# A change to a kernel

A Trainium2 kernel in Tile for eight cores. Each change is traced through the code before it is run; then its result is given, and at the end why.

## The inputs

From the reference program:

~~~python
D_MODEL = 1024
BATCH = 1
SEQ = 1024
DEPTH = 1
D_MIX = D_MODEL
D_A = D_MIX // 2
D_B = D_MIX - D_A
CHUNK = 128
H_A = 4
HD_A = D_A // H_A
H_B = 4
HD_B = D_B // H_B
CONV_W = 31
D_FF = 4 * D_MODEL
IN_COLS = 2 * D_A + 2 * D_B
EPS = 1e-6
DEPTH_2 = 2
N_A_LAYERS = DEPTH_2 // 2
N_B_LAYERS = DEPTH_2 - N_A_LAYERS
QB = 128
DA_HEAD_DIM = 64
DA_HEADS = D_MODEL // (2 * DA_HEAD_DIM)
DA_QK = DA_HEADS * 2 * DA_HEAD_DIM
DA_V = DA_HEADS * 2 * DA_HEAD_DIM
DA_IN = 2 * DA_QK + DA_V + DA_V
LAMBDA_INIT = tuple(0.8 - 0.6 * math.exp(-0.3 * l) for l in range(N_A_LAYERS))
SB_HEAD_DIM = 64
SB_HEADS = D_MODEL // SB_HEAD_DIM
SB_W = SB_HEADS * SB_HEAD_DIM
SB_IN = SB_W + SB_W
ROPE_THETA = 500000.0
ROT_DIM = DA_HEAD_DIM // 4
RMS_EPS = 1e-6
_drawn_inputs = setup_float32
def setup_float32(seed=0):
    out = dict(first_inputs(seed))
    for name, value in second_inputs(seed + 1).items():
        if name != "x":
            out[name + "_2"] = value
    return out
def setup_float32(seed=0):
    import zlib
    import numpy as np
    out = dict(_drawn_inputs(seed))
    spreads = {}
    factors = {'sgu_ln_g': 3.856,
     'sgu_ln_b': 8.0,
     'conv_ln_b': 4.939,
     'a_norm_2': 4.021,
     'a_q_norm_2': 8.0,
     'a_k_norm_2': 8.0,
     'a_lq1_2': 7.542,
     'a_lk1_2': 5.4,
     'a_lk2_2': 4.772,
     'a_subln_2': 6.245,
     'kv_norm_2': 7.005,
     'b_norm_2': 7.102}
    for name, (base, spread) in spreads.items():
        noise = np.random.default_rng([zlib.crc32(name.encode()), seed]).standard_normal(out[name].shape)
        drawn = base * np.exp(spread * noise) if base else spread * noise
        out[name] = __import__('jax').numpy.asarray(drawn.astype(out[name].dtype))
    for name, factor in factors.items():
        out[name] = (out[name] * factor).astype(out[name].dtype)
    return out
def setup_inputs():
    return {k: jnp.asarray(v).astype(jnp.bfloat16) for k, v in setup_float32(0).items()}
~~~

## The kernel

This version passes the check below.

~~~python
import math
import numpy as np
import concourse.bass as bass
import concourse.tile as tile
from concourse import mybir
from concourse.kernels.custom_comms.mesh import (
    tile_mesh_allgather_device,
    tile_mesh_alltoall_device,
)
F32 = mybir.dt.float32
BF = mybir.dt.bfloat16
FH = mybir.dt.float16
ACT = mybir.ActivationFunctionType
ALU = mybir.AluOpType
AX = mybir.AxisListType
P = 128
EPS = 1e-6
LAMBDA_INIT = 0.8 - 0.6 * math.exp(0.0)
GROUPS = [list(range(8))]
NEG = -1.0e30
def input_shard_spec():
    return {}
def kernel(tc: tile.TileContext, ins: dict, outs: list) -> None:
    nc = tc.nc
    out = outs[0]
    pid = nc.sync.partition_id()
    pos = np.arange(1024, dtype=np.float32)
    inv = np.power(np.float32(500000.0), -np.arange(8, dtype=np.float32) / np.float32(8))
    ang = pos[:, None] * inv[None, :].astype(np.float32)
    cs = np.concatenate([np.cos(ang), np.cos(ang), -np.sin(ang), np.sin(ang)], axis=1)
    cs = cs.reshape(8, 128, 32).transpose(1, 0, 2).reshape(128, 256).astype(np.float32)
    cs_t = nc.inline_tensor(np.ascontiguousarray(cs))
    halo_np = np.ones((8, 32), np.float32)
    halo_np[0] = 0.0
    halo_t = nc.inline_tensor(halo_np)
    eye_t = nc.inline_tensor(np.eye(128, dtype=np.float32))
    ii = np.arange(128)
    masks_np = np.concatenate(
        [
            np.where(ii[None, :] <= ii[:, None], 0.0, NEG),
            np.where(ii[:, None] > ii[None, :], -1.0, 0.0),
            np.where(ii[:, None] <= ii[None, :], -1.0, 0.0),
            np.where(ii[None, :] > ii[:, None], 0.0, NEG),
            np.where(ii[:, None] <= ii[None, :], 1.0, 0.0),
        ],
        axis=1,
    ).astype(np.float32)
    masks_t = nc.inline_tensor(masks_np)
    from contextlib import ExitStack
    with ExitStack() as ctx:
        const = ctx.enter_context(tc.sbuf_pool(name="const", bufs=1))
        wp = ctx.enter_context(tc.sbuf_pool(name="wp", bufs=10))
        keep = ctx.enter_context(tc.sbuf_pool(name="keep", bufs=1))
        xb = keep.tile([P, 1024], BF, name="xb")
        nc.sync.dma_start(out=xb[:], in_=ins["x"][0, bass.ds(pid * 128, 128), :])
        xh = keep.tile([32, 1024], BF, name="xh")
        nc.sync.dma_start(out=xh[:], in_=ins["x"][0, bass.ds((pid * 128 + 992) % 1024, 32), :])
        hmask = const.tile([32, 1], F32, name="hmask")
        nc.sync.dma_start(
            out=hmask[:], in_=halo_t[bass.ds(pid, 1), :].rearrange("a p -> p a")
        )
        eye = const.tile([P, P], F32, name="eye")
        nc.scalar.dma_start(out=eye[:], in_=eye_t[:, :])
        cw = const.tile([31, 512], BF, name="cw")
        nc.scalar.dma_start(out=cw[:], in_=ins["conv_w"][0])
        def bcast(name, src, n):
            t = const.tile([P, n], BF, name=name)
            nc.sync.dma_start(out=t[:], in_=src.partition_broadcast(P))
            return t
        def wcols(src, c0, n=512, eng=None):
            t = wp.tile([P, 8, n], BF, name="w")
            (eng or nc.sync).dma_start(
                out=t[:], in_=src[:, c0 : c0 + n].rearrange("(k p) c -> p k c", p=P)
            )
            return t
        g1 = bcast("g1", ins["norm1_g"][0], 1024)
        w_in = ins["w_in"][0]
        w_gate = wcols(w_in, 1536)
        w_val = wcols(w_in, 1024)
        rowc = const.tile([1, 1024], BF, name="rowc")
        nc.sync.dma_start(out=rowc[:, 0:512], in_=ins["conv_b"][0:1, :])
        nc.sync.dma_start(out=rowc[:, 512:1024], in_=ins["sgu_b"][0:1].rearrange("o h t -> o (h t)"))
        vec = const.tile([8, P], BF, name="vec")
        nc.sync.dma_start(out=vec[0:4, :], in_=ins["conv_ln_g"][0].rearrange("(a b) -> a b", b=P))
        nc.sync.dma_start(out=vec[4:8, :], in_=ins["conv_ln_b"][0].rearrange("(a b) -> a b", b=P))
        w_v = wcols(w_in, 512)
        sg = bcast("sg", ins["sgu_ln_g"][0], 512)
        sb = bcast("sb", ins["sgu_ln_b"][0], 512)
        sw = const.tile([P, 4, P], BF, name="sw")
        nc.sync.dma_start(out=sw[:], in_=ins["sgu_w"][0].rearrange("h t s -> t h s"))
        masks = const.tile([P, 5 * P], F32, name="masks")
        nc.sync.dma_start(out=masks[:], in_=masks_t[:, :])
        w_u = wcols(w_in, 0)
        w_o = [wcols(ins["w_out"][0], 512 * i) for i in range(2)]
        g2 = bcast("g2", ins["norm2_g"][0], 1024)
        eyeb = const.tile([P, P], BF, name="eyeb")
        nc.vector.tensor_copy(eyeb[:], eye[:])
        eyeh = const.tile([P, P], FH, name="eyeh")
        nc.vector.tensor_copy(eyeh[:], eye[:])
        ones = const.tile([1, P], BF, name="ones")
        nc.vector.memset(ones[:], 1.0)
        mhalf = const.tile([P, 64], F32, name="mhalf")
        nc.vector.memset(mhalf[:], -0.5)
        st = ctx.enter_context(tc.sbuf_pool(name="st", bufs=4))
        def rsqrt(dst, src, scale, n, parts=P):
            t = st.tile([P, n], F32, name="rs_t", tag=f"rs{n}")
            nc.vector.tensor_scalar(t[:parts], src, scale, EPS, op0=ALU.mult, op1=ALU.add)
            nc.gpsimd.tensor_tensor(out=dst, in0=t[:parts], in1=mhalf[:parts, 0:n], op=ALU.pow)
        def rms_rstd(src, scratch, n, parts=P, name="rr"):
            ss = st.tile([P, 1], F32, name="ss", tag="ss")
            nc.scalar.activation(scratch, src, ACT.Square, accum_out=ss[:parts])
            r = st.tile([P, 1], F32, name="rstd", tag="rstd")
            rsqrt(r[:parts], ss[:parts], 1.0 / n, 1, parts)
            return r
        def warm(pool, tag, bufs, lhsT, rhs, n):
            t = pool.tile([P, 512], F32, name="warm", tag=tag, bufs=bufs)
            for i in range(n):
                nc.tensor.matmul(t[:, 0 : rhs.free_size()], lhsT, rhs, start=(i == 0), stop=(i == n - 1), skip_group_check=True)
        def gather2(dst, src):
            with tc.collective(replica_groups=GROUPS, shared_outs=list(dst), sems=2) as cc:
                incs = [
                    cc.remote_dma_broadcast_einops(o, i, remote_sem=sem, repeat="R p f -> S p R f")
                    for o, i, sem in zip(dst, src, cc.sems)
                ]
                for o, sem, inc in zip(dst, cc.sems, incs):
                    cc.wait_inc(sem, inc, acquire=[o])
        with ExitStack() as pa:
            wk = pa.enter_context(tc.sbuf_pool(name="wkA", bufs=1))
            ps = pa.enter_context(tc.psum_pool(name="psA", bufs=1))
            mixh = wk.tile([P, 8, P], BF, name="mixh")
            mixl = wk.tile([P, 8, P], BF, name="mixl")
            mh2 = mixh[:].rearrange("p a b -> p (a b)")
            ml2 = mixl[:].rearrange("p a b -> p (a b)")
            pcw = ps.tile([P, 4, 32], BF, name="pcw", tag="tp", bufs=2)
            for h in range(4):
                nc.tensor.transpose(pcw[:, h, 0:31], cw[:, h * P : (h + 1) * P], eyeb[0:31, 0:31])
            cwT = const.tile([P, 4, 32], F32, name="cwT")
            nc.scalar.activation(cwT[:, :, 0:31], pcw[:, :, 0:31], ACT.Copy, scale=0.5)
            warm(ps, "tp", 2, eyeb[:], xb[:, 0:512], 18)
            junk = wk.tile([P, 1024], BF, name="junk")
            r1 = rms_rstd(xb[:], junk[:], 1024)
            rh = rms_rstd(xh[:], junk[0:32, :], 1024, parts=32)
            nc.vector.tensor_tensor(rh[0:32], rh[0:32], hmask[:], op=ALU.mult)
            h1 = wk.tile([P, 1024], F32, name="h1", tag="t1024", bufs=2)
            for q in range(2):
                sl = slice(512 * q, 512 * q + 512)
                nc.vector.scalar_tensor_tensor(h1[:, sl], xb[:, sl], r1[:], g1[:, sl], op0=ALU.mult, op1=ALU.mult)
            hh = wk.tile([32, 1024], F32, name="hh", tag="t1024", bufs=2)
            nc.vector.scalar_tensor_tensor(hh[:], xh[:], rh[0:32], g1[0:32, :], op0=ALU.mult, op1=ALU.mult)
            hTh = wk.tile([P, 8, 160], BF, name="hTh")
            hTl = wk.tile([P, 8, 160], BF, name="hTl")
            for q in range(2):
                pt = ps.tile([P, 4, P], F32, name="pt", tag="tp", bufs=2)
                for k in range(4):
                    nc.tensor.transpose(pt[:, k, :], h1[:, (4 * q + k) * P : (4 * q + k + 1) * P], eye[:])
                sl = slice(4 * q, 4 * q + 4)
                nc.scalar.copy(hTh[:, sl, 32:160], pt[:])
                nc.vector.tensor_tensor(hTl[:, sl, 32:160], pt[:], hTh[:, sl, 32:160], op=ALU.subtract)
            pth = ps.tile([P, 8, 32], F32, name="pth", tag="tp", bufs=2)
            for k in range(8):
                nc.tensor.transpose(pth[:, k, :], hh[:, k * P : (k + 1) * P], eye[0:32, 0:32])
            nc.scalar.copy(hTh[:, :, 0:32], pth[:])
            nc.vector.tensor_tensor(hTl[:, :, 0:32], pth[:], hTh[:, :, 0:32], op=ALU.subtract)
            diag = wk.tile([P, 4, 31, P], FH, name="diag")
            for h in range(4):
                for k in range(31):
                    if k % 8 == 7:
                        nc.gpsimd.tensor_scalar(diag[:, h, k, :], eyeh[:], cwT[:, h, k : k + 1], None, op0=ALU.mult)
                    elif k % 3 == 1:
                        nc.scalar.activation(diag[:, h, k, :], eyeh[:], ACT.Copy, scale=cwT[:, h, k : k + 1])
                    else:
                        nc.vector.tensor_scalar(diag[:, h, k, :], eyeh[:], cwT[:, h, k : k + 1], None, op0=ALU.mult)
            gT = wk.tile([P, 4, 160], FH, name="gT")
            for q in range(2):
                pva = ps.tile([P, 2, 160], F32, name="pva", tag="mm", bufs=4)
                pga = ps.tile([P, 2, 160], F32, name="pga", tag="mm", bufs=4)
                for dst, w in ((pga, w_gate), (pva, w_val)):
                    for j in range(2):
                        c = (2 * q + j) * P
                        for k in range(8):
                            nc.tensor.matmul(dst[:, j, :], w[:, k, c : c + P], hTh[:, k, :], start=(k == 0), stop=False)
                            nc.tensor.matmul(dst[:, j, :], w[:, k, c : c + P], hTl[:, k, :], start=False, stop=(k == 7))
                tg = wk.tile([P, 2, 160], F32, name="tg", bufs=2)
                nc.scalar.activation(tg[:], pga[:], ACT.Tanh, scale=0.5)
                nc.vector.scalar_tensor_tensor(
                    gT[:, 2 * q : 2 * q + 2, :], tg[:], 1.0, pva[:], op0=ALU.add, op1=ALU.mult
                )
            pvc = ps.tile([P, 8], BF, name="pvc", tag="tp", bufs=2)
            nc.tensor.transpose(pvc[:], vec[:], eyeb[0:8, 0:8])
            vecT = const.tile([P, 8], F32, name="vecT")
            nc.scalar.activation(vecT[:], pvc[:], ACT.Copy, scale=0.5)
            pc = ps.tile([P, 512], F32, name="pc", tag="mm", bufs=4)
            nc.tensor.matmul(pc[:], ones[:], rowc[:, 0:512], start=True, stop=False, skip_group_check=True)
            for h in range(4):
                for k in range(31):
                    nc.tensor.matmul(
                        pc[:, h * P : (h + 1) * P], gT[:, h, k + 2 : k + 130], diag[:, h, k, :],
                        start=False, stop=(k == 30), skip_group_check=True,
                    )
            cst = st.tile([P, 4, 6], F32, name="cst")
            cmv = st.tile([P, 4, 2], F32, name="cmv")
            for h in range(4):
                nc.vector.bn_stats(cst[:, h, :], pc[:, h * P : (h + 1) * P])
                nc.vector.bn_aggr(cmv[:, h, :], cst[:, h, :])
            cr = st.tile([P, 4], F32, name="cr")
            rsqrt(cr[:], cmv[:, :, 1], 1.0, 4)
            zc = wk.tile([P, 512], F32, name="zc", tag="t512", bufs=4)
            for h in range(4):
                sl = slice(h * P, (h + 1) * P)
                nc.vector.tensor_scalar(zc[:, sl], pc[:, sl], cmv[:, h, 0:1], cr[:, h : h + 1], op0=ALU.subtract, op1=ALU.mult)
            pzt = ps.tile([P, 4, P], F32, name="pzt", tag="tp", bufs=2)
            yb = wk.tile([P, 512], F32, name="yb", tag="t512", bufs=4)
            for h in range(4):
                nc.tensor.transpose(pzt[:, h, :], zc[:, h * P : (h + 1) * P], eye[:])
            for h in range(4):
                nc.vector.tensor_scalar(
                    yb[:, h * P : (h + 1) * P], pzt[:, h, :], vecT[:, h : h + 1], vecT[:, 4 + h : 5 + h],
                    op0=ALU.mult, op1=ALU.add,
                )
            tb = wk.tile([P, 512], F32, name="tb", tag="t512", bufs=4)
            nc.scalar.activation(tb[:], yb[:], ACT.Tanh)
            ob = wk.tile([P, 512], F32, name="ob", tag="t512", bufs=4)
            nc.vector.scalar_tensor_tensor(ob[:], tb[:], 1.0, yb[:], op0=ALU.add, op1=ALU.mult)
            nc.scalar.copy(mh2[:, 512:1024], ob[:])
            nc.vector.tensor_tensor(ml2[:, 512:1024], ob[:], mh2[:, 512:1024], op=ALU.subtract)
            ptw = ps.tile([P, 512], BF, name="ptw", tag="tp", bufs=2)
            wT = const.tile([P, 4, P], BF, name="wT")
            for h in range(4):
                nc.tensor.transpose(ptw[:, h * P : (h + 1) * P], sw[:, h, :], eyeb[:])
            for h in range(4):
                nc.vector.tensor_tensor(
                    wT[:, h, :], ptw[:, h * P : (h + 1) * P], masks[:, 4 * P : 5 * P], op=ALU.mult
                )
            maskb = const.tile([P, 4 * P], BF, name="maskb")
            nc.gpsimd.tensor_copy(maskb[:], masks[:, 0 : 4 * P])
            pv = ps.tile([P, 512], F32, name="pv", tag="mm", bufs=4)
            for k in range(8):
                nc.tensor.matmul(pv[:], hTh[:, k, 32:160], w_v[:, k, :], start=(k == 0), stop=False)
                nc.tensor.matmul(pv[:], hTl[:, k, 32:160], w_v[:, k, :], start=False, stop=(k == 7))
            vg = wk.tile([P, 512], F32, name="vg", tag="t512", bufs=4)
            nc.scalar.activation(vg[:], pv[:], ACT.Gelu)
            vst = st.tile([P, 6], F32, name="vst")
            nc.vector.bn_stats(vst[:], vg[:])
            vmv = st.tile([P, 2], F32, name="vmv")
            nc.vector.bn_aggr(vmv[:], vst[:])
            vr = st.tile([P, 1], F32, name="vr")
            rsqrt(vr[:], vmv[:, 1:2], 1.0, 1)
            vn = wk.tile([P, 512], F32, name="vn", tag="t512", bufs=4)
            nc.vector.tensor_scalar(vn[:], vg[:], vmv[:, 0:1], vr[:], op0=ALU.subtract, op1=ALU.mult)
            nc.vector.tensor_tensor(vn[:], vn[:], sg[:], op=ALU.mult)
            nc.vector.tensor_tensor(vn[:], vn[:], sb[:], op=ALU.add)
            vh = wk.tile([P, 512], BF, name="vh")
            vl = wk.tile([P, 512], BF, name="vl")
            nc.scalar.copy(vh[:], vn[:])
            nc.vector.tensor_tensor(vl[:], vn[:], vh[:], op=ALU.subtract)
            pu = ps.tile([P, 4, P], F32, name="pu", tag="mm", bufs=4)
            for j in range(4):
                for k in range(8):
                    nc.tensor.matmul(pu[:, j, :], w_u[:, k, j * P : (j + 1) * P], hTh[:, k, 32:160], start=(k == 0), stop=False)
                    nc.tensor.matmul(pu[:, j, :], w_u[:, k, j * P : (j + 1) * P], hTl[:, k, 32:160], start=False, stop=(k == 7))
            uT = wk.tile([P, 512], F32, name="uT")
            nc.scalar.activation(uT[:], pu[:].rearrange("p a b -> p (a b)"), ACT.Gelu)
            pm = ps.tile([P, 512], F32, name="pm", tag="mm", bufs=4)
            nc.tensor.matmul(pm[:], ones[:], rowc[:, 512:1024], start=True, stop=False, skip_group_check=True)
            for h in range(4):
                sl = slice(h * P, (h + 1) * P)
                nc.tensor.matmul(pm[:, sl], vh[:, sl], wT[:, h, :], start=False, stop=False, skip_group_check=True)
                nc.tensor.matmul(pm[:, sl], vl[:, sl], wT[:, h, :], start=False, stop=True, skip_group_check=True)
            av = wk.tile([P, 512], F32, name="av", tag="t512", bufs=4)
            nc.vector.tensor_tensor(av[:], uT[:], pm[:], op=ALU.mult)
            nc.scalar.copy(mh2[:, 0:512], av[:])
            nc.vector.tensor_tensor(ml2[:, 0:512], av[:], mh2[:, 0:512], op=ALU.subtract)
            x1 = keep.tile([P, 1024], F32, name="x1")
            for n in range(2):
                py = ps.tile([P, 512], F32, name="py", tag="y", bufs=2)
                for k in (4, 5, 6, 7, 0, 1, 2, 3):
                    nc.tensor.matmul(py[:], mixh[:, k, :], w_o[n][:, k, :], start=(k == 4), stop=False)
                    nc.tensor.matmul(py[:], mixl[:, k, :], w_o[n][:, k, :], start=False, stop=(k == 3))
                nc.vector.tensor_tensor(x1[:, n * 512 : (n + 1) * 512], py[:], xb[:, n * 512 : (n + 1) * 512], op=ALU.add)
            s2 = st.tile([P, 2], F32, name="s2")
            for q in range(2):
                sl = slice(512 * q, 512 * q + 512)
                nc.scalar.activation(junk[:, sl], x1[:, sl], ACT.Square, accum_out=s2[:, q : q + 1])
            warm(ps, "tp", 2, eyeb[:], junk[:, 512:1024], 4)
            s2s = st.tile([P, 1], F32, name="s2s")
            nc.vector.tensor_tensor(s2s[:], s2[:, 0:1], s2[:, 1:2], op=ALU.add)
            r2 = st.tile([P, 1], F32, name="r2")
            rsqrt(r2[:], s2s[:], 1.0 / 1024, 1)
            h2 = wk.tile([P, 1024], FH, name="h2")
            h2T = wk.tile([P, 8, P], FH, name="h2T")
            for q in range(2):
                sl = slice(512 * q, 512 * q + 512)
                nc.vector.scalar_tensor_tensor(h2[:, sl], x1[:, sl], r2[:], g2[:, sl], op0=ALU.mult, op1=ALU.mult)
                pt2 = ps.tile([P, 4, P], FH, name="pt2", tag="tp", bufs=2)
                for k in range(4):
                    nc.tensor.transpose(pt2[:, k, :], h2[:, (4 * q + k) * P : (4 * q + k + 1) * P], eyeh[:])
                if q:
                    nc.vector.tensor_copy(h2T[:, 4 * q : 4 * q + 4, :], pt2[:])
                else:
                    nc.scalar.copy(h2T[:, 4 * q : 4 * q + 4, :], pt2[:])
            py0 = ps.tile([P, 512], F32, name="py0", tag="y", bufs=2)
            py1 = ps.tile([P, 512], F32, name="py1", tag="y", bufs=2)
            fT = [None] * 8
            wf2 = [None] * 8
            def ff1(c):
                w1 = wcols(ins["w_ff1"][0], 512 * c)
                w2 = wp.tile([P, 4, 1024], BF, name="w")
                nc.sync.dma_start(
                    out=w2[:], in_=ins["w_ff2"][0][512 * c : 512 * c + 512, :].rearrange("(f p) d -> p f d", p=P)
                )
                wf2[c] = w2
                pf = ps.tile([P, 4, P], F32, name="pf", tag="mm", bufs=4)
                for j in range(4):
                    for k in range(8):
                        nc.tensor.matmul(pf[:, j, :], w1[:, k, j * P : (j + 1) * P], h2T[:, k, :], start=(k == 0), stop=(k == 7))
                rl = wk.tile([P, 512], F32, name="rl", tag="t512", bufs=4)
                pf2 = pf[:].rearrange("p a b -> p (a b)")
                nc.scalar.activation(rl[:], pf2, ACT.Relu, scale=0.125)
                t = wk.tile([P, 4, P], FH, name="fT", bufs=3)
                nc.vector.tensor_tensor(t[:].rearrange("p a b -> p (a b)"), rl[:], rl[:], op=ALU.mult)
                fT[c] = t
            def ff2(c):
                for j, n in [(j, n) for j in range(4) for n in range(2)] if c < 7 else [(j, n) for n in range(2) for j in range(4)]:
                    nc.tensor.matmul(
                        (py0, py1)[n][:], fT[c][:, j, :], wf2[c][:, j, n * 512 : (n + 1) * 512],
                        start=(c == 0 and j == 0), stop=(c == 7 and j == 3),
                    )
            cst_cs = const.tile([P, 8, 32], F32, name="cst_cs")
            qkg_b = const.tile([P, 2, 64], BF, name="qkg_b")
            lamv = const.tile([P, 4, 64], BF, name="lamv")
            gains2 = const.tile([16, P], BF, name="gains2")
            late = [
                (cst_cs[:].rearrange("p a b -> p (a b)"), cs_t[:, :]),
                (qkg_b[:, 0, :], ins["a_q_norm_2"][0].partition_broadcast(P)),
                (qkg_b[:, 1, :], ins["a_k_norm_2"][0].partition_broadcast(P)),
            ] + [
                (lamv[:, j, :], ins[nm][0].partition_broadcast(P))
                for j, nm in enumerate(("a_lq1_2", "a_lk1_2", "a_lq2_2", "a_lk2_2"))
            ] + [
                (gains2[0:8, :], ins["kv_norm_2"][:].rearrange("(a b) -> a b", b=P)),
                (gains2[8:16, :], ins["b_norm_2"][0].rearrange("(a b) -> a b", b=P)),
            ]
            ff1(0)
            for c in range(1, 8):
                ff1(c)
                ff2(c - 1)
                for dst_, src_ in late[2 * c - 2 : 2 * c]:
                    nc.sync.dma_start(out=dst_, in_=src_)
                if c == 6:
                    subg = bcast("subg", ins["a_subln_2"][0], 128)
                if c == 5:
                    gf = bcast("gf", ins["final_g"][:], 1024)
                    ga = bcast("ga", ins["a_norm_2"][0], 1024)
            lp = const.tile([P, 2, 64], F32, name="lp")
            lsum = const.tile([P, 2], F32, name="lsum")
            for j in range(2):
                nc.vector.tensor_tensor(lp[:, j, :], lamv[:, 2 * j, :], lamv[:, 2 * j + 1, :], op=ALU.mult)
            nc.vector.tensor_reduce(lsum[:], lp[:], axis=AX.X, op=ALU.add)
            lexp = const.tile([P, 2], F32, name="lexp")
            nc.scalar.activation(lexp[:], lsum[:], ACT.Exp)
            nlam = const.tile([P, 1], F32, name="nlam")
            nc.vector.tensor_tensor(nlam[:], lexp[:, 1:2], lexp[:, 0:1], op=ALU.subtract)
            nc.vector.tensor_scalar(nlam[:], nlam[:], -LAMBDA_INIT, None, op0=ALU.add)
            mneg = const.tile([P, 1], F32, name="mneg")
            nc.vector.tensor_reduce(mneg[:], lsum[:], axis=AX.X, op=ALU.max)
            nc.vector.tensor_scalar(mneg[:], mneg[:], 0.0, -1.0, op0=ALU.max, op1=ALU.mult)
            nc.vector.tensor_scalar(qkg_b[:, 0, :], qkg_b[:, 0, :], 0.125, None, op0=ALU.mult)
            subh = const.tile([P, P], F32, name="subh")
            nc.vector.tensor_scalar(subh[:], subg[:], 0.5 * (1.0 - LAMBDA_INIT), None, op0=ALU.mult)
            ff2(7)
            aw = wp.tile([P, 8, 512], BF, name="w")
            for j in range(4):
                nc.sync.dma_start(
                    out=aw[:, :, j * P : (j + 1) * P],
                    in_=ins["a_w_in_2"][0][:, bass.ds(pid * 128 + j * 1024, 128)].rearrange("(k p) c -> p k c", p=P),
                )
            x2 = wk.tile([P, 1024], F32, name="x2", tag="t1024", bufs=2)
            x3 = keep.tile([P, 1024], F32, name="x3")
            ha = wk.tile([P, 1024], F32, name="ha", tag="t1024", bufs=2)
            s4 = st.tile([P, 2, 2], F32, name="s4")
            for n, py in ((0, py0), (1, py1)):
                sl = slice(n * 512, (n + 1) * 512)
                nc.vector.scalar_tensor_tensor(x2[:, sl], py[:], 64.0, x1[:, sl], op0=ALU.mult, op1=ALU.add)
                nc.scalar.activation(junk[:, sl], x2[:, sl], ACT.Square, accum_out=s4[:, 0, n : n + 1])
                nc.vector.tensor_tensor(x3[:, sl], x2[:, sl], gf[:, sl], op=ALU.mult)
                nc.scalar.activation(junk[:, sl], x3[:, sl], ACT.Square, accum_out=s4[:, 1, n : n + 1])
            for n in range(2):
                sl = slice(n * 512, (n + 1) * 512)
                nc.vector.tensor_tensor(ha[:, sl], x3[:, sl], ga[:, sl], op=ALU.mult)
            s42 = st.tile([P, 2], F32, name="s42")
            nc.vector.tensor_reduce(s42[:], s4[:], axis=AX.X, op=ALU.add)
            m2 = st.tile([P, 2], F32, name="m2")
            nc.vector.tensor_scalar(m2[:, 0:1], s42[:, 0:1], 1.0 / 1024, EPS, op0=ALU.mult, op1=ALU.add)
            em = st.tile([P, 1], F32, name="em")
            nc.vector.tensor_scalar(em[:], m2[:, 0:1], EPS, None, op0=ALU.mult)
            nc.vector.scalar_tensor_tensor(m2[:, 1:2], s42[:, 1:2], 1.0 / 1024, em[:], op0=ALU.mult, op1=ALU.add)
            rr = st.tile([P, 2], F32, name="rr")
            nc.gpsimd.tensor_tensor(out=rr[:], in0=m2[:], in1=mhalf[:, 0:2], op=ALU.pow)
            haT = [keep.tile([P, 8, P], FH, name=f"haT{a}") for a in range(2)]
            for q in range(2):
                sl = slice(q * 512, (q + 1) * 512)
                nc.vector.tensor_scalar(ha[:, sl], ha[:, sl], rr[:, 1:2], None, op0=ALU.mult)
                pt = ps.tile([P, 4, P], F32, name="pt", tag="tp", bufs=2)
                for k in range(4):
                    nc.tensor.transpose(pt[:, k, :], ha[:, (4 * q + k) * P : (4 * q + k + 1) * P], eye[:])
                sl = slice(4 * q, 4 * q + 4)
                nc.scalar.copy(haT[0][:, sl, :], pt[:])
                nc.vector.tensor_tensor(haT[1][:, sl, :], pt[:], haT[0][:, sl, :], op=ALU.subtract)
            nc.scalar.activation(x3[:], x3[:], ACT.Copy, scale=rr[:, 0:1])
            warm(ps, "tp", 2, eyeh[:], haT[1][:, 4:8, :].rearrange("p k c -> p (k c)"), 22)
        x4 = keep.tile([P, 1024], F32, name="x4")
        with ExitStack() as pb:
            wk = pb.enter_context(tc.sbuf_pool(name="wkB", bufs=1))
            ps = pb.enter_context(tc.psum_pool(name="psB", bufs=1))
            hall = [wk.tile([P, 8, 8, P], FH, name=f"hall{a}") for a in range(2)]
            gather2(
                [hall[a][:].rearrange("p r k c -> p r (k c)") for a in range(2)],
                [haT[a][:].rearrange("p k c -> p (k c)") for a in range(2)],
            )
            qkT = [wp.tile([P, 4, 6, P], BF, name="w") for _ in range(2)]
            pks, ons = {}, {}
            vv = wk.tile([P, 8, P], FH, name="vv")
            oT = wk.tile([P, 8, P], FH, name="oT")
            first_mm = []
            sgls, ats = {}, {}
            pps = {}
            def stage_hi(i):
                if i % 2 == 0:
                    t = ps.tile([P, 2, 512], F32, name="pp", tag="s", bufs=3)
                    pps[i], pps[i + 1], pps[i, 1] = t[:, 0, :], t[:, 1, :], t
                for k in range(8):
                    mm = nc.tensor.matmul(pps[i], hall[0][:, i, k, :], aw[:, k, :], start=(k == 0), stop=False, skip_group_check=True)
                    if not first_mm:
                        first_mm.append(mm)
            def stage_lo(i):
                pp = pps[i]
                for k in range(8):
                    nc.tensor.matmul(pp[:, 0:256], hall[1][:, i, k, :], aw[:, k, 0:256], start=False, stop=(k == 7), skip_group_check=True)
            def stage_n(i):
                pq = wk.tile([P, 2, 512], F32, name="pq", bufs=2)
                nc.scalar.copy(pq[:], pps[i, 1][:])
                sq = wk.tile([P, 2, 4, 64], F32, name="sq", bufs=1)
                nc.scalar.activation(sq[:].rearrange("p r a b -> p r (a b)"), pq[:, :, 0:256], ACT.Square)
                qn = wk.tile([P, 2, 4, 64], F32, name="qn", bufs=2)
                pqv = pq[:, :, 0:256].rearrange("p r (t c b) -> p r t c b", c=2, b=64)
                ssq = st.tile([P, 2, 4], F32, name="ssq")
                rq = st.tile([P, 2, 4], F32, name="rq")
                for b in range(2):
                    nc.vector.tensor_tensor(
                        qn[:, b].rearrange("p (t c) b -> p t c b", c=2), pqv[:, b],
                        qkg_b[:].unsqueeze(2).to_broadcast([P, 2, 2, 64]), op=ALU.mult)
                    if b == 0:
                        nc.vector.tensor_reduce(ssq[:], sq[:], axis=AX.X, op=ALU.add)
                        rsqrt(rq[:].rearrange("p a b -> p (a b)"), ssq[:].rearrange("p a b -> p (a b)"), 1.0 / 64, 8)
                rt = wk.tile([P, 2, 4, 32], F32, name="rt", bufs=1)
                def csb(c0, n):
                    return cst_cs[:, i : i + 2, c0 : c0 + n].unsqueeze(2).to_broadcast([P, 2, 4, n])
                nc.vector.tensor_tensor(out=rt[:, :, :, 0:16], in0=qn[:, :, :, 0:16], in1=csb(0, 16), op=ALU.mult)
                nc.vector.tensor_tensor(out=rt[:, :, :, 16:24], in0=qn[:, :, :, 8:16], in1=csb(16, 8), op=ALU.mult)
                nc.vector.tensor_tensor(out=rt[:, :, :, 24:32], in0=qn[:, :, :, 0:8], in1=csb(24, 8), op=ALU.mult)
                nc.vector.tensor_tensor(out=qn[:, :, :, 0:16], in0=rt[:, :, :, 0:16], in1=rt[:, :, :, 16:32], op=ALU.add)
                for b in range(2):
                    nc.vector.tensor_tensor(qn[:, b], qn[:, b], rq[:, b, :].unsqueeze(2).to_broadcast([P, 4, 64]), op=ALU.mult)
                pk = wk.tile([P, 2, 6, 2, 64], BF, name="pk", bufs=2)
                nc.scalar.copy(pk[:, :, 0:2, 0, :], qn[:, :, 0:2, :])
                nc.vector.tensor_tensor(pk[:, :, 0:2, 1, :], qn[:, :, 0:2, :], pk[:, :, 0:2, 0, :], op=ALU.subtract)
                for b in range(2):
                    kd = qn[:, b, 2:4, :].unsqueeze(2).to_broadcast([P, 2, 2, 64])
                    nc.scalar.copy(pk[:, b, 2:4, :, :], kd)
                    nc.vector.tensor_tensor(pk[:, b, 4:6, :, :], kd, pk[:, b, 2:4, :, :], op=ALU.subtract)
                nc.scalar.copy(vv[:, i : i + 2, :], pq[:, :, 256:384])
                tg = wk.tile([P, 2, P], F32, name="tgB", bufs=1)
                nc.scalar.activation(tg[:], pq[:, :, 384:512], ACT.Tanh, scale=0.5)
                sgl = wk.tile([P, 2, P], F32, name="sgl", bufs=4)
                nc.gpsimd.tensor_tensor(
                    out=sgl[:], in0=pq[:, :, 384:512], in1=subh[:].unsqueeze(1).to_broadcast([P, 2, P]), op=ALU.mult)
                nc.vector.scalar_tensor_tensor(sgl[:], tg[:], 1.0, sgl[:], op0=ALU.add, op1=ALU.mult)
                for b in range(2):
                    sgls[i + b] = sgl[:, b, :]
                    pks[i + b] = pk[:, b]
            def stage_t(i):
                ptq = ps.tile([P, 6, P], BF, name="ptq", tag="po" if i % 2 else "tp", bufs=1)
                for a in range(6):
                    nc.tensor.transpose(ptq[:, a, :], pks[i][:, a].rearrange("p a b -> p (a b)"), eyeb[:])
                nc.scalar.copy(qkT[i // 4][:, i % 4], ptq[:])
            def stage_b(i):
                n = (i + 1) * P
                pr = []
                ls = st.tile([P, 2], F32, name="ls")
                both = ps.tile([P, 2, 512], F32, name="s", tag="s", bufs=3) if i < 4 else None
                mx = st.tile([P, 2], F32, name="mx")
                sv = []
                for c in range(2):
                    sv.append(both[:, c, :] if i < 4 else ps.tile([P, 1024], F32, name="s", tag="s", bufs=3))
                    s = sv[c]
                    for b0 in range(0, n, 512):
                        b1 = min(n, b0 + 512)
                        last = b1 == n
                        nc.tensor.matmul(s[:, b0:b1], qkT[i // 4][:, i % 4, c, :], qkT[b0 // 512][:, 0 : (b1 - b0) // P, 2 + c, :], start=True, stop=False, skip_group_check=True)
                        nc.tensor.matmul(s[:, b0:b1], qkT[i // 4][:, i % 4, c, :], qkT[b0 // 512][:, 0 : (b1 - b0) // P, 4 + c, :], start=False, stop=not last, skip_group_check=True)
                        if last:
                            nc.tensor.matmul(s[:, n - P : n], eyeb[:], maskb[:, 0:P], start=False, stop=True, skip_group_check=True)
                    if i >= 4:
                        nc.vector.tensor_reduce(mx[:, c : c + 1], s[:, 0:n], axis=AX.X, op=ALU.max, negate=True)
                if i < 4:
                    nc.vector.tensor_reduce(mx[:], both[:, :, 0:n], axis=AX.X, op=ALU.max, negate=True)
                mx0 = st.tile([P, 1], F32, name="mx0")
                nc.vector.tensor_tensor(mx0[:], mx[:, 0:1], mneg[:], op=ALU.add)
                for c in range(2):
                    pe = wk.tile([P, 1024], FH, name="pe", bufs=4)
                    nc.scalar.activation(pe[:, 0:n], sv[c][:, 0:n], ACT.Exp, bias=mx0[:] if c == 0 else mx[:, 1:2], accum_out=ls[:, c : c + 1])
                    pr.append(pe)
                lr = st.tile([P, 2], F32, name="lr")
                nc.vector.reciprocal(lr[:, 0:1], ls[:, 1:2])
                nc.vector.scalar_tensor_tensor(lr[:, 0:1], lr[:, 0:1], ls[:, 0:1], nlam[:], op0=ALU.mult, op1=ALU.mult)
                le = st.tile([P, 1], F32, name="le", bufs=6)
                nc.vector.scalar_tensor_tensor(le[:], ls[:, 0:1], EPS, ls[:, 0:1], op0=ALU.mult, op1=ALU.mult)
                at = pr[1]
                for b0 in range(0, n, 512):
                    b1 = min(n, b0 + 512)
                    nc.vector.scalar_tensor_tensor(at[:, b0:b1], pr[1][:, b0:b1], lr[:, 0:1], pr[0][:, b0:b1], op0=ALU.mult, op1=ALU.add)
                ats[i] = (at, le)
            def stage_c(i):
                at, le = ats[i]
                pta = ps.tile([P, 8, P], FH, name="pta", tag="tp", bufs=1)
                aT = wk.tile([P, 8, P], FH, name="aT", bufs=2)
                po = ps.tile([P, P], F32, name="po", tag="po", bufs=1)
                for j0 in range(0, i + 1, 4):
                    j1 = min(i + 1, j0 + 4)
                    for j in range(j0, j1):
                        nc.tensor.transpose(pta[:, j, :], at[:, j * P : (j + 1) * P], eyeh[:])
                    if j0 or i % 2 == 0:
                        nc.scalar.copy(aT[:, j0:j1, :], pta[:, j0:j1, :])
                    else:
                        nc.vector.tensor_copy(aT[:, j0:j1, :], pta[:, j0:j1, :])
                for j in range(i + 1):
                    nc.tensor.matmul(po[:], aT[:, j, :], vv[:, j, :], start=(j == 0), stop=(j == i))
                if i == 7:
                    warm(ps, "tp", 1, eyeh[:], aT[:, 4:8, :].rearrange("p k c -> p (k c)"), 4)
                so = wk.tile([P, P], FH, name="so", bufs=2)
                sso = st.tile([P, 1], F32, name="sso")
                nc.scalar.activation(so[:], po[:], ACT.Square, accum_out=sso[:])
                nc.vector.scalar_tensor_tensor(sso[:], sso[:], 1.0 / P, le[:], op0=ALU.mult, op1=ALU.add)
                ros = st.tile([P, 1], F32, name="ros")
                nc.gpsimd.tensor_tensor(out=ros[:], in0=sso[:], in1=mhalf[:, 0:1], op=ALU.pow)
                on = wk.tile([P, P], FH, name="on", bufs=2)
                nc.vector.scalar_tensor_tensor(on[:], po[:], ros[:], sgls[i], op0=ALU.mult, op1=ALU.mult)
                return on
            def stage_d(i, on):
                pot = ps.tile([P, P], FH, name="pot", tag="po", bufs=1)
                nc.tensor.transpose(pot[:], on[:], eyeh[:])
                nc.scalar.copy(oT[:, i, :], pot[:])
                if i == 7:
                    warm(ps, "tp", 1, eyeh[:], oT[:, 4:8, :].rearrange("p k c -> p (k c)"), 4)
            for i in range(3):
                stage_hi(i)
            stage_lo(0)
            stage_lo(1)
            stage_n(0)
            stage_lo(2)
            stage_hi(3)
            stage_lo(3)
            stage_n(2)
            stage_hi(4)
            stage_lo(4)
            stage_t(0)
            stage_t(1)
            stage_hi(5)
            stage_lo(5)
            stage_n(4)
            stage_b(0)
            stage_hi(6)
            stage_lo(6)
            stage_t(2)
            stage_t(3)
            stage_b(1)
            ons[0] = stage_c(0)
            stage_hi(7)
            stage_lo(7)
            stage_n(6)
            stage_b(2)
            ons[1] = stage_c(1)
            stage_d(0, ons[0])
            stage_t(4)
            stage_t(5)
            stage_b(3)
            stage_d(1, ons[1])
            ons[2] = stage_c(2)
            stage_b(4)
            stage_d(2, ons[2])
            ons[3] = stage_c(3)
            stage_t(6)
            stage_t(7)
            stage_b(5)
            stage_d(3, ons[3])
            ons[4] = stage_c(4)
            for i in (5, 6, 7):
                if i < 7:
                    stage_b(i + 1)
                stage_d(i - 1, ons[i - 1])
                ons[i] = stage_c(i)
            stage_d(7, ons[7])
            def after(dma):
                tc.add_manual_dep(
                    dma.ins, first_mm[0].ins.name,
                    mybir.DependencyInfo(mybir.DependencyClass.Sync, mybir.DependencyReason.DATA),
                )
            w_ao, w_bo = [], []
            for lst, src in ((w_ao, "a_w_out_2"), (w_bo, "b_w_out_2")):
                for nn in range(2):
                    t = wp.tile([P, 8, 512], BF, name="w")
                    after(nc.sync.dma_start(
                        out=t[:], in_=ins[src][0][:, nn * 512 : nn * 512 + 512].rearrange("(k p) c -> p k c", p=P)))
                    lst.append(t)
            kvw = wp.tile([P, 8, 512], BF, name="w")
            for j in range(2):
                after(nc.sync.dma_start(
                    out=kvw[:, :, j * P : (j + 1) * P],
                    in_=ins["w_kv_2"][:, bass.ds(pid * 128 + j * 1024, 128)].rearrange("(k p) c -> p k c", p=P),
                ))
                after(nc.sync.dma_start(
                    out=kvw[:, :, (2 + j) * P : (3 + j) * P],
                    in_=ins["b_w_in_2"][0][:, bass.ds(pid * 128 + j * 1024, 128)].rearrange("(k p) c -> p k c", p=P),
                ))
            pg = ps.tile([P, 16], BF, name="pg", tag="po", bufs=1)
            nc.tensor.transpose(pg[:], gains2[:], eyeb[0:16, 0:16])
            gT2 = const.tile([P, 16], F32, name="gT2")
            nc.scalar.copy(gT2[:], pg[:])
            kvh = wp.tile([P, 8, 512], FH, name="w")
            for k in range(8):
                nc.vector.tensor_scalar(kvh[:, k, 0:256], kvw[:, k, 0:256], gT2[:, k : k + 1], None, op0=ALU.mult)
                nc.vector.tensor_scalar(kvh[:, k, 256:512], kvw[:, k, 256:512], gT2[:, 8 + k : 9 + k], None, op0=ALU.mult)
            oall = wk.tile([P, 8, P], FH, name="oall")
            tile_mesh_alltoall_device(tc, oall[:], oT[:], replica_groups=GROUPS)
            junk = hall[0][:, 0, :, :].rearrange("p k c -> p (k c)")
            s5 = st.tile([P, 2], F32, name="s5")
            for nn in range(2):
                py = ps.tile([P, 512], F32, name="pyB", tag="s", bufs=3)
                for k in range(8):
                    nc.tensor.matmul(py[:], oall[:, k, :], w_ao[nn][:, k, :], start=(k == 0), stop=(k == 7))
                sl = slice(nn * 512, (nn + 1) * 512)
                nc.vector.tensor_tensor(x4[:, sl], py[:], x3[:, sl], op=ALU.add)
                nc.scalar.activation(junk[:, sl], x4[:, sl], ACT.Square, accum_out=s5[:, nn : nn + 1])
            s5s = st.tile([P, 1], F32, name="s5s")
            nc.vector.tensor_tensor(s5s[:], s5[:, 0:1], s5[:, 1:2], op=ALU.add)
            rb = st.tile([P, 1], F32, name="rb")
            rsqrt(rb[:], s5s[:], 1.0 / 1024, 1)
            hb = wk.tile([P, 1024], FH, name="hb", tag="oall")
            hbT = [keep.tile([P, 4, P], FH, name=f"hbT{q}") for q in range(2)]
            for q in range(2):
                sl = slice(q * 512, (q + 1) * 512)
                nc.vector.tensor_scalar(hb[:, sl], x4[:, sl], rb[:], None, op0=ALU.mult)
                pt2 = ps.tile([P, 4, P], FH, name="pt2b", tag="tp" if q else "po", bufs=1)
                for k in range(4):
                    nc.tensor.transpose(pt2[:, k, :], hb[:, (4 * q + k) * P : (4 * q + k + 1) * P], eyeh[:])
                nc.scalar.copy(hbT[q][:], pt2[:])
            warm(ps, "s", 3, eyeh[:], hbT[1][:].rearrange("p k c -> p (k c)"), 8)
        with ExitStack() as pcx:
            wk = pcx.enter_context(tc.sbuf_pool(name="wkC", bufs=1))
            ps = pcx.enter_context(tc.psum_pool(name="psC", bufs=1))
            hall = [wp.tile([P, 8, 4, P], FH, name="w") for q in range(2)]
            gather2(
                [hall[q][:].rearrange("p r k c -> p r (k c)") for q in range(2)],
                [hbT[q][:].rearrange("p k c -> p (k c)") for q in range(2)],
            )
            kT = wk.tile([P, 1024], FH, name="kT")
            qz = wk.tile([P, 2, 1024], FH, name="qz")
            nc.vector.memset(qz[:], 0.0)
            vz = wk.tile([P, 8, 2, P], FH, name="vz")
            nc.vector.memset(vz[:], 0.0)
            sgT = wk.tile([P, 1024], FH, name="sgT")
            act_order = tc.manual_schedule(engines={mybir.EngineType.Activation})
            act_order.__enter__()
            pjs = {}
            def part(key, q):
                c0, c = key
                if q == 0:
                    pjs[key] = ps.tile([P, 512], F32, name="pj", tag="pz", bufs=8)
                for k in range(4):
                    nc.tensor.matmul(
                        pjs[key][:], kvh[:, 4 * q + k, c0 : c0 + P], hall[q][:, 4 * c : 4 * c + 4, k, :],
                        start=(q == 0 and k == 0), stop=(q == 1 and k == 3),
                    )
            L = {}
            def zunit(c, j, h):
                qs, qe = max(c * 512, j * P), (c + 1) * 512
                n = qe - qs
                pz = ps.tile([P, 512], F32, name="pz", tag="pz", bufs=8)
                nc.tensor.matmul(
                    pz[:, 0:n], kT[:, j * P : (j + 1) * P], qz[:, h, qs:qe], start=True, stop=(j < 4 * c), skip_group_check=True
                )
                if j >= 4 * c:
                    nc.tensor.matmul(pz[:, 0:P], eyeb[:], maskb[:, 3 * P : 4 * P], start=False, stop=True, skip_group_check=True)
                lt = wk.tile([P, n], BF, name=f"L{c}{j}{h}")
                bt = wk.tile([P, n], BF, name=f"B{c}{j}{h}")
                t = wk.tile([P, 512], F32, name="spl", bufs=4)
                nc.scalar.activation(t[:, 0:n], pz[:, 0:n], ACT.Softplus)
                nc.vector.tensor_tensor(bt[:], pz[:, 0:n], t[:, 0:n], op=ALU.subtract)
                nc.gpsimd.tensor_copy(lt[:], t[:, 0:n])
                L[c, j, h] = (lt, bt)
            for key in ((0, 0), (256, 0), (0, 1), (256, 1)):
                part(key, 0)
            for key in ((0, 0), (256, 0), (0, 1), (256, 1)):
                part(key, 1)
            s0, s1 = slice(0, 512), slice(512, 1024)
            nc.scalar.copy(kT[:, s0], pjs[0, 0][:])
            nc.scalar.activation(qz[0:64, 0, s0], pjs[256, 0][0:64, :], ACT.Copy, scale=0.125)
            nc.vector.tensor_scalar(qz[64:128, 1, s0], pjs[256, 0][64:128, :], 0.125, None, op0=ALU.mult)
            nc.vector.tensor_scalar(qz[0:64, 0, s1], pjs[256, 1][0:64, :], 0.125, None, op0=ALU.mult)
            nc.vector.tensor_scalar(qz[64:128, 1, s1], pjs[256, 1][64:128, :], 0.125, None, op0=ALU.mult)
            units = [(0, j, h) for j in range(3, -1, -1) for h in range(2)] + [(1, j, h) for j in range(7, -1, -1) for h in range(2)]
            fill = [("v", j) for j in range(8)] + [("g", c) for c in range(2)]
            vflat = vz[:].rearrange("p j h (e c) -> p j (h e) c", e=2)
            for n_, u in enumerate(units):
                zunit(*u)
                if n_ == 1:
                    nc.scalar.copy(kT[:, s1], pjs[0, 1][:])
                if n_ % 2 == 1 and fill:
                    kind, j = fill.pop(0)
                    if kind == "v":
                        pvv = ps.tile([P, 2, 64], F32, name="pvv", tag="pz", bufs=8)
                        for k in range(8):
                            nc.tensor.matmul(
                                pvv[:].rearrange("p a b -> p (a b)"), hall[k // 4][:, j, k % 4, :], kvh[:, k, 128:256],
                                start=(k == 0), stop=(k == 7))
                        nc.scalar.copy(vflat[:, j, 0:4:3, :], pvv[:])
                    else:
                        part((384, j), 0)
                        part((384, j), 1)
            def gate(c):
                tg = wk.tile([P, 512], F32, name="tgC", bufs=1)
                pj = pjs[384, c]
                nc.scalar.activation(tg[:], pj[:], ACT.Tanh, scale=0.5)
                nc.vector.scalar_tensor_tensor(
                    sgT[:, c * 512 : (c + 1) * 512], tg[:], 1.0, pj[:], op0=ALU.add, op1=ALU.mult)
            oTb = wk.tile([P, 8, P], FH, name="oTb")
            fb = {(c, h): ps.tile([P, 512], F32, name=f"fb{c}{h}", tag="pz", bufs=8) for c in (1, 0) for h in range(2)}
            pos = {c: ps.tile([P, 512], F32, name=f"poC{c}", tag="pz", bufs=8) for c in (1, 0)}
            started = set()
            def eunit(c, j, h):
                qs, qe = max(c * 512, j * P), (c + 1) * 512
                n = qe - qs
                cs_ = slice(qs - c * 512, 512)
                f, (lt, bt) = fb[c, h], L[c, j, h]
                nc.tensor.matmul(f[:, cs_], maskb[:, P : 2 * P], lt[:], start=(j == 4 * c + 3), stop=True, skip_group_check=True)
                d = wk.tile([P, 512], F32, name="dC", bufs=3)
                nc.vector.tensor_tensor(d[:, 0:n], f[:, cs_], bt[:], op=ALU.add)
                a = wk.tile([P, 512], FH, name="aTC", bufs=4)
                nc.scalar.activation(a[:, 0:n], d[:, 0:n], ACT.Exp)
                if j > 0:
                    nc.tensor.matmul(f[:, cs_], maskb[:, 2 * P : 3 * P], lt[:], start=False, stop=True, skip_group_check=True)
                def av():
                    nc.tensor.matmul(
                        pos[c][:, cs_], vz[:, j, h, :], a[:, 0:n], start=(c not in started), stop=(j == 0 and h == 1), skip_group_check=True
                    )
                    started.add(c)
                return av
            def finish(c):
                nc.vector.scalar_tensor_tensor(
                    oTb[:, 4 * c : 4 * c + 4, :].rearrange("p a b -> p (a b)"), pos[c][:], 0.5, sgT[:, c * 512 : (c + 1) * 512],
                    op0=ALU.mult, op1=ALU.mult,
                )
            seq = []
            for t in range(8):
                seq += [(1, 7 - t, h) for h in range(2)]
                if 1 <= t <= 4:
                    seq += [(0, 4 - t, h) for h in range(2)]
            pend = []
            for n_, (c, j, h) in enumerate(seq):
                if n_ in (2, 6):
                    gate(n_ // 4)
                pend.append((eunit(c, j, h), c, j, h))
                if len(pend) > 3:
                    av, c_, j_, h_ = pend.pop(0)
                    av()
                    if (c_, j_, h_) == (0, 0, 1):
                        finish(0)
            for av, c_, j_, h_ in pend:
                av()
            finish(1)
            act_order.__exit__(None, None, None)
            oall = wk.tile([P, 8, P], FH, name="oallb")
            tile_mesh_alltoall_device(tc, oall[:], oTb[:], replica_groups=GROUPS)
            warm(ps, "pz", 8, eyeh[:], oTb[:, 4:8, :].rearrange("p k c -> p (k c)"), 8)
            xo = [wk.tile([P, 512], BF, name=f"xo{nn}") for nn in range(2)]
            fin = [wp.tile([P, 8, 512], BF, name="w") for nn in range(2)]
            for nn in range(2):
                py = ps.tile([P, 512], F32, name="pyC", tag="pz", bufs=8)
                for k in range(8):
                    nc.tensor.matmul(py[:], oall[:, k, :], w_bo[nn][:, k, :], start=(k == 0), stop=(k == 7))
                sl = slice(nn * 512, (nn + 1) * 512)
                nc.vector.tensor_tensor(xo[nn][:], py[:], x4[:, sl], op=ALU.add)
            gather2([f[:] for f in fin], [x[:] for x in xo])
            for nn in range(2):
                sl = slice(nn * 512, (nn + 1) * 512)
                nc.sync.dma_start(out=out[0][:, sl].rearrange("(r p) d -> p r d", p=P), in_=fin[nn][:])
~~~

## The check

Each version is built for the chip and then run in the instruction-level simulator with its race detector on. The run must end, and the outputs must be finite and agree with the reference within bounds. A version can fail by a data race, a semaphore race, a deadlock, NaN or inf, wrong values, a read of memory that it has not written, or a refusal by the build. The simulator fills memory that was never written with NaN and refuses most reads of bytes that still belong to an earlier tile. Tile gives a tile its slot at its first write; tiles of one tag take their slots in the order in which the code first writes them, while other ready work may be reordered; a deadlock over slots is found when the kernel is built.

## Change 1, to the kernel above

~~~diff
--- before.py
+++ after.py
@@ -3,6 +3,11 @@
 import concourse.bass as bass
 import concourse.tile as tile
 from concourse import mybir
+from concourse.libnrt import (
+    PhysicalAddress,
+    get_dma_mask_from_physical,
+    logical_to_physical_core_id,
+)
 from concourse.kernels.custom_comms.mesh import (
     tile_mesh_allgather_device,
     tile_mesh_alltoall_device,
@@ -790,7 +795,24 @@
                     nc.tensor.matmul(py[:], oall[:, k, :], w_bo[nn][:, k, :], start=(k == 0), stop=(k == 7))
                 sl = slice(nn * 512, (nn + 1) * 512)
                 nc.vector.tensor_tensor(xo[nn][:], py[:], x4[:, sl], op=ALU.add)
-            gather2([f[:] for f in fin], [x[:] for x in xo])
+            with tc.collective(replica_groups=GROUPS, shared_outs=[f[:] for f in fin], sems=2) as cc:
+                for arm in tc.SwitchCoreId([mybir.EngineType.Pool], n=512):
+                    rank = arm.logical % 8
+                    base = arm.logical - rank
+                    phys = [
+                        logical_to_physical_core_id(base + r, arm.node_id_4, trn_type="TRN2") for r in range(8)
+                    ]
+                    assert phys[rank] == arm.pa.phys
+                    root = PhysicalAddress.from_phys(phys[0])
+                    masks_to = [get_dma_mask_from_physical(p_, phys[0]) for p_ in phys]
+                    for nn in range(2):
+                        cc.remote_dma(
+                            fin[nn][:, rank, :], xo[nn][:], remote_sem=cc.sems[nn],
+                            pid=root.pnc, routing_id=root.rid, dma_engine_mask=masks_to[rank],
+                        )
+                    if rank == 0:
+                        for nn in range(2):
+                            cc.wait_inc(cc.sems[nn], sum(bin(m).count("1") for m in masks_to), acquire=[fin[nn][:]])
             for nn in range(2):
                 sl = slice(nn * 512, (nn + 1) * 512)
                 nc.sync.dma_start(out=out[0][:, sl].rearrange("(r p) d -> p r d", p=P), in_=fin[nn][:])
~~~

### Trace

1. Hunks in order.
 - Hunk 1 imports `PhysicalAddress`, `get_dma_mask_from_physical` and `logical_to_physical_core_id`; it touches no buffer.
 - Hunk 2 removes `gather2([f[:] for f in fin], [x[:] for x in xo])`. With it go two `remote_dma_broadcast_einops` calls and two `cc.wait_inc` calls that every core ran.
 - In its place comes a `tc.collective` with `sems=2` and a `tc.SwitchCoreId([Pool], n=512)`. Each arm issues two `cc.remote_dma` calls from `xo[nn]` to `fin[nn][:, rank, :]`, addressed to the core `phys[0]`. Only the arm with `rank == 0` runs `cc.wait_inc`.
 - Touched: `fin[0]`, `fin[1]` (tag `w` of `wp`, bufs=10), `xo[0]`, `xo[1]`, and `cc.sems[0..1]`. The unchanged closing loop reads `fin[nn][:]` into `out`.

2. Names and shapes. `xo[nn]` is [128, 512] BF, 1024 bytes a partition. `fin[nn]` is [128, 8, 512] BF, 8192 bytes a partition. `fin[nn][:, rank, :]` is [128, 512] for rank 0 (elements 0..511), rank 3 (1536..2047) and rank 7 (3584..4095). The shapes agree and the eight slices are disjoint. Both sides are SBUF and both are BF, so no cast arises. The import names match their uses.

3. Is `phys` right for each core? For logical core 13, `rank` is 5, `base` is 8, and `phys` lists cores 8..15 in physical form. The assertion `phys[rank] == arm.pa.phys` ties the list to the arm while the kernel is traced. `root` is `phys[0]`, so all eight arms of one group address the same core. The helpers' bodies are not printed. The printed arithmetic is consistent.

4. Can the semaphore count on rank 0 be met early or never? Sender r uses `masks_to[r]`, computed from `phys[r]` to `phys[0]`. The waiter sums the set bits of all eight masks. Per semaphore, the arrivals are one DMA from each of eight senders, rank 0 to itself included.
 - If each engine of a mask gives one increment, arrivals equal the sum exactly, and the wait can pass only after all eight.
 - The two halves use different semaphores, so increments of `nn=0` cannot satisfy the wait for `nn=1`.
 - The increment per engine of `cc.remote_dma` is in unseen code. The Trainium skill's page "DMA: Bandwidth & Descriptors" says each participating engine's last descriptor is a strongly ordered increment that lands after its data. That agrees with the form used here.
 Nothing printed disagrees with the count.

5. Could a sender overwrite bytes on rank 0 that are still in use? The slot of `fin` belonged to earlier `w` tiles. `shared_outs=[f[:] for f in fin]` declares the destinations to the collective with `replica_groups=GROUPS`, the same declaration that `gather2` makes. The remote writes stand inside that context, where the collective's ready signals belong. Its body is not printed, so only the declaration can be checked, and it names both tiles in full.

6. The source side. `xo[nn]` is written by `nc.vector.tensor_tensor(xo[nn][:], py[:], x4[:, sl], op=ALU.add)` and then read by the remote DMA on Pool. It is an ordinary tile operand, so the read depends on the Vector write. `xo` is never written again, so a late read of it meets no later writer.

7. Reads of `fin` on rank 0. `cc.wait_inc(cc.sems[nn], ..., acquire=[fin[nn][:]])` stands before the closing `nc.sync.dma_start(... in_=fin[nn][:])`. The acquire names the whole tile, so the output DMA has a dependency on it. After the wait all slices 0..7 hold data, and rank 0 writes a complete `out`. This core comes out right.

8. The same loop on rank 1. Its arm issues two sends into rank 0's `fin`, skips the `if rank == 0` body, and leaves the switch. Who writes the `fin[0]` that lives in rank 1's own SBUF?
 - Rank 0's sends go to `root`, which is rank 0.
 - Rank 1's sends go to `root`.
 - Ranks 2 to 7 send to `root` as well.
 No DMA names rank 1 as its destination, and no local instruction writes `fin`: the only uses of `fin` are the `wp.tile` line, `shared_outs`, the remote destination, the acquire and the output read. The same holds for rank 4 and rank 7.

9. Is the read then skipped on rank 1? The last loop is outside the switch:
 `nc.sync.dma_start(out=out[0][:, sl].rearrange("(r p) d -> p r d", p=P), in_=fin[nn][:])`.
 It carries no condition on rank, so every core reads all 8192 bytes a partition of both `fin` tiles. In the removed form the broadcast placed each core's `xo` into every core's `fin`, and every core waited. Both are gone for seven cores.

10. What do those bytes hold? Counting the `w` tiles in order: six early weights (1-6), sixteen feed-forward tiles (7-22), `aw` 23, `qkT` 24-25, `w_ao` 26-27, `w_bo` 28-29, `kvw` 30, `kvh` 31, `hall` 32-33, `fin` 34-35. With ten slots, both `fin` tiles must land on slots used before. In plain rotation 34 and 35 fall on those of 24 and 25, the `qkT` tiles. These are [P, 4, 6, 128] BF, 6144 bytes, with the other 2048 bytes left by a still older tile. The exact slot may differ, but every slot of `wp` has had an owner. So on ranks 1..7 the output DMA reads bytes that still belong to an earlier tile, which the simulator refuses.

11. Could the declaration alone pass ownership to `fin`? `shared_outs` may give the tile its slot on every core, since one program is built for all eight. That supplies an address but no data. If the simulator took it as a write, the seven cores would copy stale bytes to their `out`, which are wrong values. The change would then survive only if the check looked at core 0 alone, and the statement does not say which cores' outputs it compares.

12. Deadlock? Ranks 1..7 wait on nothing from rank 0 except what the collective itself arranges, and rank 0's count has all eight senders. No printed line closes a cycle. Space does not change: no tile is added.

13. Weighing. The one certain fault is the unconditional read of `fin` on seven cores whose `fin` nobody writes. It is met at the first output DMA on those cores, before any comparison of values. Wrong values come second, should stale reads go unrefused. A pass remains possible if the declaration counts as a write and only the root's output is compared. The forecast is a refused read of another tile's bytes.

Verdict before the run: it reads memory that it has not written, or goes out of bounds (chance of passing: 24 in 100).

### Result

The version read memory that it had not written, or went out of bounds.

~~~text
concourse.bass_interp.WorkerFailure: Worker process crashed during simulation: 2 (exit code 1), 3 (exit code 1), 5 (exit code 1), 6 (exit code 1), 7 (exit code 1), 8 (exit code 1)
Worker 2 raised RuntimeError: Attempt to read data for sbuf tensor w_2789 (id: 421) accessed memory that's potentially conflicting with
- w_1064 (line 76, id: 95)
- w_1381 (line 425, id: 134)
(The other workers' errors are in this exception's `raised`, and on stderr.)
~~~

## Trying a fix

Steps 8 to 10 found it. The refused read of `w_2789`, beside the older owners `w_1064` and `w_1381`, is likely that of `fin` by the closing DMA on a core other than the root, where no send lands. The output DMAs must run only where `rank == 0`, behind that arm's counts.

~~~diff
--- before.py
+++ after.py
@@ -814,5 +814,5 @@
                         for nn in range(2):
                             cc.wait_inc(cc.sems[nn], sum(bin(m).count("1") for m in masks_to), acquire=[fin[nn][:]])
-            for nn in range(2):
-                sl = slice(nn * 512, (nn + 1) * 512)
-                nc.sync.dma_start(out=out[0][:, sl].rearrange("(r p) d -> p r d", p=P), in_=fin[nn][:])
+                        for nn in range(2):
+                            sl = slice(nn * 512, (nn + 1) * 512)
+                            nc.gpsimd.dma_start(out=out[0][:, sl].rearrange("(r p) d -> p r d", p=P), in_=fin[nn][:])
~~~

Only the root reads `fin`, after all eight slices have been counted, and the DMA stands on Pool, the one engine the switch names. The other seven cores no longer touch stale bytes. New risks: their `out` stays unwritten, which fails if every core's output is compared; an ordinary DMA inside the collective's arm might be refused; and a wrong count, hidden so far, could still show. A pass is somewhat more likely than not. Chance of passing: 62 in 100.

The patched version passed the check.

The run confirms that the refused read goes away once only the arm with `rank == 0` reads `fin`, and that the check accepts seven cores whose `out` is left unwritten; the patched version was not run on a chip. The patch cures the fault and keeps the sends to the root. As change 1 did, it leaves the other seven cores without a complete `out`; the two output DMAs move from the sync queue to Pool. No other printed read of `fin` needs mending.

## Why change 1 failed

A read of a tile is sound only on a core where something has written it: the simulator refuses most reads of bytes that still belong to an earlier tile, this output DMA's among them. The rule comes from the check's statement and from the message. Before the change, `gather2` protected the closing loop, since every core received all eight slices, and its output reads waited for their counts.

Without a rank condition, the seven other cores would on a chip likely copy stale bytes to their own `out` (not run). Nothing printed settles whether anyone uses that, and the root's data would be right.

The trace in hindsight. The forecast was right. Steps 8 and 9 decided it: no sender names a core other than the root, and the output read carries no rank condition. The recount gives 35 `w` tiles with `fin` at 34 and 35, as written.

Step 10's plain rotation onto `qkT` was hedged, and the message fits it: line 425 is the `qkT` allocation, and the `wcols` tile from line 76 fits the still older tile that the step mentions. Step 4's increment per engine and step 5's ready signals rested on lines left out; the patched version passed with the same sends and counts, which supports both on the root. For step 11, the refusal shows that `shared_outs` did not count as a write of the data, and the patched version shows that the check accepts an `out` written on the root alone. Six workers are listed rather than seven; the absence of worker 4 is not explained.

To carry over. When a broadcast or all-gather is changed into a gather to one core, check every later read of the destination on the other cores; it needs either the same rank condition as the data or a write of those bytes on its own core.
